# Sign-folded Winograd block products with add-only weight sums, and residual addition by accumulating DMA in the down projection

A Trainium2 kernel in Tile, reviewed for correctness before it was run.

## The reference

~~~python
import jax, jax.numpy as jnp
from jax import lax
import numpy as np
D_MODEL = 1024
BATCH = 1
SEQ = 1024
DEPTH = 1
CHUNK = 64
RET_HEADS = 4
RET_DK = 128
RET_DV = 256
RET_QK_WIDTH = RET_HEADS * RET_DK
RET_V_WIDTH = RET_HEADS * RET_DV
LRU_WIDTH = 1024
LRU_BLOCKS = 4
LRU_BLOCK = LRU_WIDTH // LRU_BLOCKS
LRU_CONV = 4
LRU_C = 8.0
LRU_MIN_RAD = 0.9
LRU_MAX_RAD = 0.999
D_FF = 3 * D_MODEL
FFN_CONV = 3
ROPE_BASE = 10000.0
RMS_EPS = 1e-6
GN_EPS = 1e-6
IN_SIZES = (RET_QK_WIDTH, RET_QK_WIDTH, RET_V_WIDTH, RET_V_WIDTH,
            LRU_WIDTH, LRU_WIDTH, D_MODEL, D_MODEL)
D_IN = sum(IN_SIZES)
SPLIT_POINTS = tuple(sum(IN_SIZES[:i + 1]) for i in range(len(IN_SIZES) - 1))
kernel_name = "chunk_causal_retention_rglru_gated_hybrid"
def rms_norm(x, w):
    x32 = x.astype(jnp.float32)
    y = x32 * lax.rsqrt(jnp.mean(x32 * x32, axis=-1, keepdims=True) + RMS_EPS)
    return (y * w.astype(jnp.float32)).astype(x.dtype)
def causal_depthwise_conv(x, w, b):
    k_width, channels = w.shape
    y = lax.conv_general_dilated(
        x, w[:, None, :].astype(x.dtype), window_strides=(1,),
        padding=[(k_width - 1, 0)], dimension_numbers=("NWC", "WIO", "NWC"),
        feature_group_count=channels)
    return y + b.astype(x.dtype)
def rotary(x, positions):
    half = x.shape[-1] // 2
    inv_freq = ROPE_BASE ** (-jnp.arange(half, dtype=jnp.float32) / half)
    ang = positions.astype(jnp.float32)[..., None] * inv_freq
    cos = jnp.cos(ang)[:, :, None, :]
    sin = jnp.sin(ang)[:, :, None, :]
    x32 = x.astype(jnp.float32)
    x1, x2 = x32[..., :half], x32[..., half:]
    return jnp.concatenate([x1 * cos - x2 * sin, x1 * sin + x2 * cos], axis=-1).astype(x.dtype)
def chunkwise_retention(q, k, v):
    bsz, seq, heads, dk = q.shape
    dv = v.shape[-1]
    n_chunks = seq // CHUNK
    log_gamma = jnp.log1p(-jnp.power(2.0, -5.0 - jnp.arange(heads, dtype=jnp.float32)))
    idx = jnp.arange(CHUNK, dtype=jnp.float32)
    dist = jnp.abs(idx[:, None] - idx[None, :])
    intra_decay = jnp.exp(log_gamma[:, None, None] * dist)
    q_decay = jnp.exp(log_gamma[:, None] * (idx + 1.0))
    k_decay = jnp.exp(log_gamma[:, None] * (CHUNK - 1.0 - idx))
    chunk_decay = jnp.exp(log_gamma * CHUNK)
    def to_chunks(t):
        return t.astype(jnp.float32).reshape(bsz, n_chunks, CHUNK, heads, -1).transpose(1, 0, 3, 2, 4)
    qc, kc, vc = to_chunks(q), to_chunks(k), to_chunks(v)
    def step(state, inp):
        qi, ki, vi = inp
        scores = jnp.einsum("bhid,bhjd->bhij", qi, ki) * intra_decay
        out = (jnp.einsum("bhij,bhjv->bhiv", scores, vi)
               + jnp.einsum("bhid,bhdv->bhiv", qi * q_decay[:, :, None], state))
        state = (state * chunk_decay[:, None, None]
                 + jnp.einsum("bhjd,bhjv->bhdv", ki * k_decay[:, :, None], vi))
        return state, out
    state0 = jnp.zeros((bsz, heads, dk, dv), jnp.float32)
    _, out = lax.scan(step, state0, (qc, kc, vc))
    return out.transpose(1, 0, 3, 2, 4).reshape(bsz, seq, heads, dv)
def head_group_norm(o, w):
    bsz, seq, heads, dv = o.shape
    mu = jnp.mean(o, axis=-1, keepdims=True)
    var = jnp.mean(jnp.square(o - mu), axis=-1, keepdims=True)
    y = (o - mu) * lax.rsqrt(var + GN_EPS)
    return y.reshape(bsz, seq, heads * dv) * w.astype(jnp.float32)
def _linear_recurrence_combine(e1, e2):
    a1, b1 = e1
    a2, b2 = e2
    return a1 * a2, a2 * b1 + b2
def rg_lru(x, w_r, b_r, w_i, b_i, lam):
    bsz, seq, width = x.shape
    x32 = x.astype(jnp.float32)
    xb = x32.reshape(bsz, seq, LRU_BLOCKS, LRU_BLOCK)
    r = jax.nn.sigmoid(jnp.einsum("bsni,nij->bsnj", xb, w_r.astype(jnp.float32))
                       + b_r.astype(jnp.float32)).reshape(bsz, seq, width)
    i = jax.nn.sigmoid(jnp.einsum("bsni,nij->bsnj", xb, w_i.astype(jnp.float32))
                       + b_i.astype(jnp.float32)).reshape(bsz, seq, width)
    log_a = -LRU_C * r * jax.nn.softplus(-lam.astype(jnp.float32))
    a = jnp.exp(log_a)
    b = jnp.sqrt(-jnp.expm1(2.0 * log_a)) * (i * x32)
    _, h = lax.associative_scan(_linear_recurrence_combine, (a, b), axis=1)
    return h
def setup_inputs(seed: int = 0) -> dict:
    key = jax.random.key(seed)
    ks = jax.random.split(key, 24)
    def nrm(k, shape, scale):
        return jax.random.normal(k, shape, jnp.float32) * scale
    def gain(k, shape):
        return 1.0 + 0.02 * jax.random.normal(k, shape, jnp.float32)
    x = jax.random.normal(ks[0], (BATCH, SEQ, D_MODEL), jnp.float32)
    start = jax.random.randint(ks[1], (BATCH, 1), 0, 64) * CHUNK
    positions = (start + jnp.arange(SEQ)[None, :]).astype(jnp.int32)
    u = jax.random.uniform(ks[12], (DEPTH, LRU_WIDTH), jnp.float32,
                           LRU_MIN_RAD ** 2, LRU_MAX_RAD ** 2)
    a0 = jnp.sqrt(u)
    lru_lambda = jnp.log(a0) - jnp.log1p(-a0)
    return {
        "x": x,
        "positions": positions,
        "norm1_w": gain(ks[2], (DEPTH, D_MODEL)),
        "w_in": nrm(ks[3], (DEPTH, D_MODEL, D_IN), D_MODEL ** -0.5),
        "merge_gate_b": nrm(ks[4], (DEPTH, 2, D_MODEL), 0.02),
        "ret_gn_w": gain(ks[5], (DEPTH, RET_V_WIDTH)),
        "w_ret_o": nrm(ks[6], (DEPTH, RET_V_WIDTH, D_MODEL), RET_V_WIDTH ** -0.5),
        "lru_conv_w": nrm(ks[7], (DEPTH, LRU_CONV, LRU_WIDTH), LRU_CONV ** -0.5),
        "lru_conv_b": nrm(ks[8], (DEPTH, LRU_WIDTH), 0.02),
        "lru_w_r": nrm(ks[9], (DEPTH, LRU_BLOCKS, LRU_BLOCK, LRU_BLOCK), LRU_BLOCK ** -0.5),
        "lru_b_r": nrm(ks[10], (DEPTH, LRU_BLOCKS, LRU_BLOCK), 0.02),
        "lru_w_i": nrm(ks[11], (DEPTH, LRU_BLOCKS, LRU_BLOCK, LRU_BLOCK), LRU_BLOCK ** -0.5),
        "lru_b_i": nrm(ks[13], (DEPTH, LRU_BLOCKS, LRU_BLOCK), 0.02),
        "lru_lambda": lru_lambda,
        "w_lru_o": nrm(ks[14], (DEPTH, LRU_WIDTH, D_MODEL), LRU_WIDTH ** -0.5),
        "w_out": nrm(ks[15], (DEPTH, D_MODEL, D_MODEL), D_MODEL ** -0.5),
        "norm2_w": gain(ks[16], (DEPTH, D_MODEL)),
        "ffn_w_up": nrm(ks[17], (DEPTH, D_MODEL, 2 * D_FF), D_MODEL ** -0.5),
        "ffn_conv_w": nrm(ks[18], (DEPTH, FFN_CONV, D_FF), FFN_CONV ** -0.5),
        "ffn_conv_b": nrm(ks[19], (DEPTH, D_FF), 0.02),
        "ffn_w_down": nrm(ks[20], (DEPTH, D_FF, D_MODEL), D_FF ** -0.5),
        "norm_f_w": gain(ks[21], (D_MODEL,)),
    }
def reference(x, positions, norm1_w, w_in, merge_gate_b, ret_gn_w, w_ret_o,
              lru_conv_w, lru_conv_b, lru_w_r, lru_b_r, lru_w_i, lru_b_i, lru_lambda,
              w_lru_o, w_out, norm2_w, ffn_w_up, ffn_conv_w, ffn_conv_b, ffn_w_down,
              norm_f_w):
    bsz, seq, _ = x.shape
    for l in range(DEPTH):
        h = rms_norm(x, norm1_w[l])
        proj = h @ w_in[l]
        q, k, v, g_ret, x_lru, y_lru, gate_ret, gate_lru = jnp.split(proj, SPLIT_POINTS, axis=-1)
        q = rotary(q.reshape(bsz, seq, RET_HEADS, RET_DK), positions)
        k = rotary(k.reshape(bsz, seq, RET_HEADS, RET_DK), positions) * (RET_DK ** -0.5)
        o = chunkwise_retention(q, k, v.reshape(bsz, seq, RET_HEADS, RET_DV))
        o = head_group_norm(o, ret_gn_w[l])
        y_a = (o * jax.nn.silu(g_ret.astype(jnp.float32))).astype(x.dtype) @ w_ret_o[l]
        xc = causal_depthwise_conv(x_lru, lru_conv_w[l], lru_conv_b[l])
        hl = rg_lru(xc, lru_w_r[l], lru_b_r[l], lru_w_i[l], lru_b_i[l], lru_lambda[l])
        y_b = (hl * jax.nn.gelu(y_lru.astype(jnp.float32))).astype(x.dtype) @ w_lru_o[l]
        mix = (jax.nn.sigmoid(gate_ret + merge_gate_b[l, 0]) * y_a
               + jax.nn.sigmoid(gate_lru + merge_gate_b[l, 1]) * y_b)
        x = x + mix @ w_out[l]
        h = rms_norm(x, norm2_w[l])
        up = h @ ffn_w_up[l]
        gate, val = jnp.split(up, [D_FF], axis=-1)
        gate = causal_depthwise_conv(gate, ffn_conv_w[l], ffn_conv_b[l])
        x = x + (jax.nn.gelu(gate) * val) @ ffn_w_down[l]
    return rms_norm(x, norm_f_w)
_drawn_inputs = setup_inputs
def setup_inputs(seed=0):
    import zlib
    import numpy as np
    out = dict(_drawn_inputs(seed))
    spreads = {}
    factors = {'norm1_w': 3.523,
     'merge_gate_b': 8.0,
     'ret_gn_w': 7.903,
     'lru_conv_b': 9.326,
     'lru_b_r': 52.314,
     'lru_b_i': 39.811,
     'norm2_w': 12.268,
     'ffn_conv_b': 17.492,
     'norm_f_w': 7.543}
    for name, (base, spread) in spreads.items():
        noise = np.random.default_rng([zlib.crc32(name.encode()), seed]).standard_normal(out[name].shape)
        drawn = base * np.exp(spread * noise) if base else spread * noise
        out[name] = __import__('jax').numpy.asarray(drawn.astype(out[name].dtype))
    for name, factor in factors.items():
        out[name] = (out[name] * factor).astype(out[name].dtype)
    return out
~~~

## The kernel before

This version passed the check below.

Parts that the change does not touch are left out, as marked.

~~~python
import heapq
import math
import sys
from collections import deque
from contextlib import contextmanager
import numpy as np
import concourse.bass as bass
import concourse.tile as tile
from concourse import mybir
from concourse._compat import with_exitstack
F32 = mybir.dt.float32
F32R = mybir.dt.float32r
I32 = mybir.dt.int32
AF = mybir.ActivationFunctionType
ALU = mybir.AluOpType
P = 128
D = 1024
T = 1024
KT = 8
TH = 512
FF = 3072
HEADS = 4
EPS = 1e-6
_PARAMS = [
# ... lines 25 to 28 left out
PCOL = {}
# ... lines 30 to 33 left out
NPAR = _n
C_INVF, C_KDEC, C_GEPS, C_MASK, C_ID = 0, 1, 5, 9, 9 + 512
NCONST = 9 + 512 + 128
def _consts():
    c = np.zeros((P, NCONST), np.float64)
    c[:, C_INVF] = np.tile((10000.0 ** (-(np.arange(64) / 64.0))).astype(np.float32), 2)
# ... lines 40 to 54 left out
def _bits(x, n):
# ... lines 56 to 59 left out
    return math.trunc(x * s) / s
def _turn_pieces(scale):
    from fractions import Fraction
    pi = Fraction(314159265358979323846264338327950288419716939937510, 10 ** 50)
# ... lines 64 to 72 left out
class VT:
    __slots__ = ("kind", "shape", "dt", "acc", "real", "slot", "left", "plan", "end", "name", "whole", "tracked")
    def __init__(self, kind, shape, dt, name):
        self.kind, self.shape, self.dt, self.name = kind, shape, dt, name
        self.acc = []
# ... lines 78 to 81 left out
class Fixed:
    __slots__ = ("real", "shape", "acc", "tracked", "whole", "kind", "dt")
    def __init__(self, real, shape, tracked=True):
        self.real, self.shape, self.tracked = real, tuple(shape), tracked
        self.acc = []
        self.whole = False
        self.kind = self.dt = None
class Ref:
    __slots__ = ("base", "ops", "shape", "box", "dims")
    def __init__(self, base, ops=(), shape=None, box=None, dims=()):
        self.base, self.ops = base, ops
        self.shape = tuple(base.shape) if shape is None else shape
# ... lines 94 to 112 left out
    def bitcast(self, dt):
        return Ref(self.base, self.ops + (("bitcast", dt),), self.shape, self.box or ())
    def rearrange(self, pat, **kw):
        return Ref(self.base, self.ops + (("rearrange", pat, kw),), self.shape, self.box or ())
    def to_broadcast(self, shape):
# ... lines 118 to 147 left out
TABLES = {AF.Gelu_apprx_tanh: "gelu", AF.Sigmoid: "sig", AF.Tanh: "exp", AF.Exp: "exp", AF.Sqrt: "sqrt",
          AF.Silu: "silu", AF.Sin: "silu"}
class Engine:
    def __init__(self, prog, name):
        self.prog, self.name = prog, name
    def __getattr__(self, how):
        def call(*args, **kw):
            return self.prog.add(self, how, args, kw, sys._getframe(1).f_lineno)
        return call
class Prog:
    CAP = {"u": 0, "sm": 0, "g": 0, "a": 0}
    def __init__(self):
        self.ops = []
        self.t = self.BEGIN
# ... lines 162 to 164 left out
        self.floor = -1e9
    def add(self, eng, how, args, kw, line):
        o = Op()
        o.i, o.eng, o.how, o.args, o.kw = len(self.ops), eng.name, how, args, kw
# ... lines 169 to 207 left out
    def cost(self, o, how, n, outs, ins, args, kw):
# ... lines 209 to 217 left out
        elif o.eng == "DVE":
# ... lines 219 to 222 left out
            elif how == "tensor_tensor_scan":
                c = 2 * n / 0.96
            elif how in ("bn_stats", "bn_aggr"):
                c = max(r.n for r in ins) / 0.96
            else:
                c = n / 0.96
            o.occ, o.lat = c + (125 if scal else 70), c + (250 if scal else 195)
            if "accum_out" in kw:
                o.occ += 130
                o.lat += 130
            o.occ += 25
        elif o.eng == "ACT":
            c = n / 1.2
            func = args[2] if how == "activation" else None
            o.tab = TABLES.get(func)
            extra = (60 if scal else 0) + (20 if func is not None else 0)
            o.occ, o.lat = c + (52 if ps else 95) + extra, c + (195 if ps else 230) + extra
            if "accum_out" in kw:
                o.occ += 150
                o.lat += 200
            o.occ += 20
        elif how == "dma_start":
            size = math.prod(args[0].shape) * 4
            o.dma = size
            o.occ = 420 if o.eng == "SP" else 800
            o.lat = 2700
        else:
            o.occ, o.lat = n * 2.0 + 100, n * 2.0 + 200
    def plan(self):
        ops = self.ops
        asap = [0.0] * len(ops)
        for o in ops:
            t = o.pos if o.eng == "PE" and not o.side else 0.0
            for q, l in o.pred:
                t = max(t, asap[q.i] + l)
            asap[o.i] = t
        left = [len(o.succ) for o in ops]
        le = [1e18] * len(ops)
        heap = []
        back = {"DVE": 1e18, "ACT": 1e18, "SP": 1e18, "POOL": 1e18}
        def push(o):
            latest = le[o.i]
            if o.eng == "PE" and not o.side:
                latest = o.pos
            else:
                if not o.succ:
                    latest = min(latest, max(asap[o.i], o.pos) + (o.slack or 6000.0))
                if any(isinstance(a, Ref) and a.psum for a in o.args[1:]):
                    latest = min(latest, max(asap[o.i], o.pos) + (o.slack or 1000.0))
# ... lines 272 to 277 left out
        while heap:
# ... lines 279 to 284 left out
            for q, l in o.pred:
                le[q.i] = min(le[q.i], latest - l)
                left[q.i] -= 1
                if left[q.i] == 0:
                    push(q)
    def run(self, caps):
        best = None
        for _ in range(int(self.ROUNDS)):
# ... lines 293 to 316 left out
    def forward(self, caps):
# ... lines 318 to 324 left out
        STEP = 500.0
# ... lines 326 to 332 left out
        for o in ops:
            for v in o.uses:
                s, e = vts.get(v, (1e18, -1e18))
                vts[v] = (min(s, o.ls), max(e, o.ls + o.lat))
                v.left += 1
        for v, (s, e) in vts.items():
            v.plan, v.end = s, e
            if v.kind == "u":
                occ[bin_(s):bin_(e) + 1] += 1
        free = {k: [(0.0, i) for i in range(n)] for k, n in caps.items()}
        hold = {}
        nleft = [len(o.pred) for o in ops]
        ready = {"DVE": [], "ACT": [], "SP": [], "POOL": [], "PE": []}
        main = deque(o for o in ops if o.eng == "PE" and not o.side)
        soon = {e: [] for e in ready}
        for o in ops:
            o.ready = 0.0
            if nleft[o.i] == 0 and not (o.eng == "PE" and not o.side):
                heapq.heappush(soon[o.eng], (0.0, o.i))
        clock = {e: 0.0 for e in ready}
        dma_free = 0.0
        tab = None
        order = []
        slip = 0.0
        CAPU = caps["u"]
        events = []
        n = 0
        heapq.heappush(events, 0.0)
        last = -1.0
        def logical(t):
            return min(t - slip, main[0].pos + 500.0) if main else t - slip
        def can(o, t):
            need = [v for v in o.uses if v.slot is None]
            for v in need:
                f = free[v.kind]
                if not f or f[0][0] > t:
                    return False
                if v.kind == "u":
                    now = logical(t)
                    if now < v.plan:
                        if now < v.plan - (self.FETCH if o.dma else self.EARLY) or len(f) <= self.SPARE:
                            return False
                        a, b = bin_(now), bin_(v.plan)
                        if b > a and occ[a:b].max() + len(need) > CAPU - self.SPARE:
                            return False
            return True
        def start(o, t):
            nonlocal dma_free, tab, slip, n
            o.start = t
            lat, oc = o.lat, o.occ
            if o.eng == "ACT" and o.tab and o.tab != tab:
                tab = o.tab
                lat += 1290
                oc += 1290
            if o.dma:
                arrive = max(t + 700, dma_free)
                dma_free = arrive + o.dma / 262144 * self.TILE
                lat = max(dma_free + 900 - t, 2300.0)
            clock[o.eng] = t + oc
            done = t + lat
            order.append(o)
            n += 1
            o.allocs = [v for v in o.uses if v.slot is None]
            for v in o.allocs:
                _, v.slot = heapq.heappop(free[v.kind])
                if v.kind == "u":
                    now = logical(t)
                    if now < v.plan:
                        occ[bin_(now):bin_(v.plan)] += 1
            for v in o.uses:
                v.left -= 1
                hold[v] = max(hold.get(v, 0.0), done)
                if v.left == 0:
                    heapq.heappush(free[v.kind], (hold[v] + 60, v.slot))
                    heapq.heappush(events, hold[v] + 60)
                    if v.kind == "u":
                        now = logical(hold[v] + 60)
                        if now < v.end:
                            occ[bin_(now) + 1:bin_(v.end) + 1] -= 1
            for q, l in o.succ:
                q.ready = max(q.ready, t + l + lat - o.lat)
# ... lines 414 to 470 left out
    EAGER = 3000.0
    EARLY = 30000.0
    FETCH = 20000.0
    ROUNDS = 1
    BEGIN = 5000.0
    TILE = 800.0
    SPARE = 2
    SWITCH = 6000.0
    LOOK = 12
    def emit(self, engines, make):
        at = {}
        for o in self.order:
            if o.line not in at:
                at[o.line] = eval(compile("\n" * (o.line - 1) + "lambda f, a, k: f(*a, **k)", __file__, "eval"))
            for v in o.allocs:
                v.real = make(v)
            real = engines[o.eng]
            args = [a.ap() if isinstance(a, Ref) else a for a in o.args]
            kw = {k: a.ap() if isinstance(a, Ref) else a for k, a in o.kw.items()}
            at[o.line](getattr(real, o.how), args, kw)
SMALL = (("par", (P, NPAR)), ("cst", (P, NCONST)), ("st", (P, 16)), ("nst", (P, 5, 8)), ("lt", (P, 2, 8)),
         ("tails", (P, 2, 4)), ("state0", (P, 256)), ("state1", (P, 256)), ("bst", (P, 4, 6)),
         ("mv", (P, 4, 2)), ("rs", (P, 3, 4)))
SPILL = (("og", (KT, P, T)), ("u", (KT, P, T)), ("y", (KT, P, T)), ("sg", (2, KT, P, T)), ("t1", (KT, P, T)),
         ("x1", (T, D)), ("td", (3, 4, 4, P, TH)), ("to", (2, 4, 4, P, TH)), ("ff", (3, 8, 2, P, 4, P)))
PASSES = ((0, 0), (0, 1), (1, 0))
ORD_T = ("A11", "A12", "A21", "A22")
CAPS = {"u": 100, "sm": 4, "g": 6, "a": 2}
STD_L = 4
STD_U = 2
STD_W = 4
STD_RO = 1
STD_LO = 0
RATE = 2.5
SLACK = 45000.0
SEQ = "g g g g y0 y1 h0 x0 y2 h1 x1 g y3 h2 x2 g h3 x3 g g"
class Job:
    def __init__(self, src, op, emit, post=None, fast=True, pre=None, fetch=None, js=(0, 1, 2, 3)):
        self.src, self.op, self.emit, self.post = src, op, emit, post
        self.fast, self.pre, self.fetch = fast, pre, fetch
        self.js = js
def record(prog, fx):
    V, S, G, PE, SY = (Engine(prog, n) for n in ("DVE", "ACT", "POOL", "PE", "SP"))
    ST = SY
    par, cst, st, nst, lt, tails = (fx[n] for n in ("par", "cst", "st", "nst", "lt", "tails"))
    rst, bst, mv, rs = fx["rst"], fx["bst"], fx["mv"], fx["rs"]
    og_d, u_d, y_d, sg_d, t1_d, x1_d, td_d, to_d, ff_d = (
        fx[n] for n in ("og_d", "u_d", "y_d", "sg_d", "t1_d", "x1_d", "td_d", "to_d", "ff_d"))
    x, positions, normf, w_in, w_ro, w_lo, w_out, w_up, w_dn, w_gate, out, xt = (
        fx[n] for n in ("x", "positions", "normf", "w_in", "w_ro", "w_lo", "w_out", "w_up", "w_dn", "w_gate", "out", "xt"))
    ident = cst[:, C_ID:C_ID + P]
    def get(name, dt=F32):
# ... lines 523 to 525 left out
    def bank(kind="g"):
        return Ref(VT(kind, (P, TH), F32, kind))
    def pc(name, i):
        return par[:, PCOL[name] + i:PCOL[name] + i + 1]
    @contextmanager
    def within(slack, side=False):
        was = prog.slack, prog.side
        prog.slack, prog.side = slack, side
        yield
        prog.slack, prog.side = was
    def split(src, name):
        hi, lo = get(name + "h", F32R), get(name + "l", F32R)
        S.copy(hi, src)
        V.tensor_sub(lo, src, hi.bitcast(F32))
        return hi, lo
    def blocks(jb):
        raw, blk = {}, {}
        def load(nm):
            if nm not in raw:
                t = get("wr")
                SY.dma_start(t, jb.src(int(nm[1]) - 1, int(nm[2]) - 1))
                raw[nm] = t
            return raw[nm]
        def block(nm):
            if nm in blk:
                return blk[nm]
            if not jb.fast or nm in ("A11", "A12", "A22"):
                s = load(nm)
            elif nm == "S1":
                s = raw["s"] = get("ws")
                V.tensor_add(s, load("A21"), load("A22"))
            elif nm == "S2":
                s = raw["s"]
                V.tensor_sub(s, s, raw["A11"])
            elif nm == "S3":
                s = raw["A11"]
                V.tensor_sub(s, s, raw["A21"])
            else:
                s = raw["s"]
                V.tensor_sub(s, raw["A12"], s)
            blk[nm] = split(s, "w")
            return blk[nm]
        return block
    back = deque()
    def advance(budget):
        budget *= max(1, len(back))
        while back and budget > 0:
            prog.floor = 60000.0
            with within(SLACK, True):
                c = next(back[0], None)
            prog.floor = -1e9
            if c is None:
                back.popleft()
            else:
# ... lines 580 to 583 left out
    def mm_std(group):
        made = [blocks(jb) for jb in group]
        for h in range(2):
            for jb, block in zip(group, made):
# ... lines 588 to 597 left out
                for m in range(2):
                    with within(3000.0):
                        jb.emit(m, h, ps[m], None)
                if h == 1:
                    after(jb)
    def mm_fast(jb, op):
        block = blocks(jb)
        X, Y, Z = bank(), bank(), bank()
        def prod(ps, an, bn, first):
            w = block(an)
            n = 0
            for j in jb.js:
                c = slice(128 * j, 128 * j + 128)
                o = op[bn, j]
                for a, b in PASSES:
                    PE.matmul(ps, w[a][:, c], o[b], start=first and n == 0, stop=n == 11,
                              skip_group_check=True)
                    n += 1
            advance(RATE)
        def keep(ps):
            u = get("pk")
            with within(1200.0):
                S.copy(u, ps)
            return u
        def more(u, m, c):
            if jb.pre is not None and (m, c) in jb.pre:
                with within(3000.0):
                    V.tensor_add(u, u, jb.fetch(m, c))
        def total(u, ps, m, c):
            with within(1200.0):
                V.tensor_add(u, ps, u)
            with within(3000.0):
                jb.emit(m, c, u, u)
        prod(X, "A11", "B11", True)
        s1 = keep(X)
        more(s1, 0, 0)
        prod(Z, "S1", "T1", True)
        z = keep(Z)
        more(z, 1, 1)
        prod(X, "S2", "T2", False)
        u2 = keep(X)
        more(u2, 0, 1)
        prod(Y, "A12", "B21", True)
        total(s1, Y, 0, 0)
        prod(X, "S3", "T3", False)
        total(z, X, 1, 1)
        prod(Z, "S4", "B22", False)
        total(u2, Z, 0, 1)
        prod(X, "A22", "T4", False)
        with within(1500.0):
            jb.emit(1, 0, X, None)
    def after(jb):
        g = jb.post() if jb.post is not None else None
        if g is not None:
            back.append(g)
    def run(jobs):
        jobs = deque(jobs)
        while jobs:
            jb = jobs.popleft()
            if jb.fast:
                mm_fast(jb, jb.op)
                after(jb)
                continue
            group = [jb]
            while jobs and not jobs[0].fast and jobs[0].op is jb.op:
                group.append(jobs.popleft())
            mm_std(group)
    def pair_src(w, i):
        return lambda m, kh: w[i, 2 * m + kh]
    def rstd_of(dst, var, tmp):
        S.activation(tmp, var, AF.Sqrt)
        V.reciprocal(dst, tmp)
        V.tensor_mul(tmp, dst, dst)
        V.tensor_mul(tmp, tmp, var)
        V.tensor_scalar(tmp, tmp, -0.5, 1.5, ALU.mult, ALU.add)
        V.tensor_mul(dst, dst, tmp)
    def sums_of(fetch, dst, j):
        b = {(kh, c): fetch(f"B{kh + 1}{c + 1}", j) for kh in range(2) for c in range(2)}
        yield 1.0
        t = get("ds")
        V.tensor_sub(t, b[0, 1], b[0, 0])
        SY.dma_start(dst[0, j], t)
        yield 1.0
        V.tensor_sub(b[0, 1], b[1, 1], b[0, 1])
        SY.dma_start(dst[2, j], b[0, 1])
        yield 1.0
        V.tensor_sub(b[1, 1], b[1, 1], t)
        SY.dma_start(dst[1, j], b[1, 1])
        yield 1.0
        V.tensor_sub(b[1, 0], b[1, 0], b[1, 1])
        SY.dma_start(dst[3, j], b[1, 0])
        yield 1.0
    def sums_from(op, src):
        for i in range(4):
            for j in range(4):
                t = get("td")
                SY.dma_start(t, src[i, j])
                op[f"T{i + 1}", j] = split(t, "b")
    def tsets(op, fetch):
        for j in range(4):
            b11, b12, b21, b22 = (fetch(n, j) for n in ("B11", "B12", "B21", "B22"))
            t1, t2 = get("ts"), get("ts")
            V.tensor_sub(t1, b12, b11)
            op["T1", j] = split(t1, "b")
            V.tensor_sub(t2, b22, t1)
            op["T2", j] = split(t2, "b")
            V.tensor_sub(b12, b22, b12)
            op["T3", j] = split(b12, "b")
            V.tensor_sub(t2, b21, t2)
            op["T4", j] = split(t2, "b")
    rrow = {}
    def rows_of(r, side):
        one = sm()
        V.memset(one, 1.0)
        for h in range(2):
            with within(1000.0, side):
                row = bank()
                for t in range(4):
                    dg = sm()
                    V.tensor_scalar(dg, ident, r[:, 4 * h + t:4 * h + t + 1], None, ALU.mult)
                    PE.matmul(row[:, 128 * t:128 * t + 128], one, dg, start=True, stop=True)
                rrow[h] = get("row")
                S.copy(rrow[h], row)
    def start_transposed():
        raw = {}
        for h in range(2):
            for k in range(KT):
                t = raw[k, h] = get("xc")
                SY.dma_start(t, xt[k, :, TH * h:TH * h + TH])
                hi, lo = get("hh", F32R), get("hl", F32R)
                S.activation(hi, t, AF.Copy, scale=pc("norm1_w", k))
# ... lines 729 to 774 left out
    def rotary_tables():
        MAGIC = 12582912.0
# ... lines 777 to 782 left out
        V.tensor_scalar(ang, ang, cst[:, C_INVF:C_INVF + 1], None, ALU.mult)
        def rnd(dst, src, scale=1.0):
            V.tensor_scalar(dst, src, scale, MAGIC, ALU.mult, ALU.add)
            V.tensor_scalar(dst, dst, -MAGIC, None, ALU.add)
# ... lines 787 to 820 left out
        for z in (ang, r):
            V.tensor_scalar(z, z, lim, -lim, ALU.min, ALU.max)
        S.activation(a, ang, AF.Sin)
        S.activation(f, r, AF.Sin)
        V.tensor_scalar(m, a, -1.0, None, ALU.mult)
        for hf in range(2):
            c, s = get("cos"), get("sin")
            src = slice(64 * hf, 64 * hf + 64)
            SY.dma_start(c[0:64, :], f[src, :])
            SY.dma_start(c[64:128, :], f[src, :])
            SY.dma_start(s[0:64, :], m[src, :])
            SY.dma_start(s[64:128, :], a[src, :])
            rot["c", hf], rot["s", hf] = c, s
    xl = {}
    def emit_to(d, name, func=None):
        def emit(m, h, src, unit):
            t = get(name) if unit is None else unit
            if func is not None:
                S.activation(t, src, func)
            elif unit is None:
                S.copy(t, src)
            d[m, h] = t
        return emit
    def emit_y(n):
        def emit(m, h, src, unit):
            t = get("y") if unit is None else unit
            S.activation(t, src, AF.Gelu_apprx_tanh)
            ST.dma_start(y_d[2 * n + m, :, TH * h:TH * h + TH], t)
        return emit
    def lru_block(n, xl):
        wg = []
        for g in range(2):
            wr = get("wgr")
            SY.dma_start(wr, w_gate[n, g])
            wg.append(split(wr, "wg"))
            yield 0.6
        carry = {}
        for h in range(2):
            xc, xs = [], []
            for m in range(2):
                ch = 2 * n + m
                c = get("xc")
                src = xl[m, h]
                S.activation(c, src, AF.Identity, bias=pc("lru_conv_b", ch), scale=pc("lru_conv_w", 24 + ch))
                for s in (1, 2, 3):
                    yield 0.6
                    w = pc("lru_conv_w", 8 * (3 - s) + ch)
                    V.scalar_tensor_tensor(c[:, s:], src[:, :TH - s], w, c[:, s:], ALU.mult, ALU.add)
                    if h == 1:
# ... lines 870 to 945 left out
    def retention_head(hd, qk, vv):
        cur = 0
        mask = cst[:, C_MASK + 128 * hd:C_MASK + 128 * hd + 128]
        for h in range(2):
# ... lines 950 to 992 left out
            for b in range(4):
                o = ob[h, b // 2][:, 256 * (b % 2):256 * (b % 2) + 256]
                V.tensor_scalar(o, o, mv[:, b, 0:1], rs[:, 1, b:b + 1], ALU.subtract, ALU.mult)
                yield 0.3
    def ret_out(hd, gg):
        for h in range(2):
            for m in range(2):
# ... lines 1000 to 1002 left out
                    PE.transpose(ps[:, 128 * b:128 * b + 128], ob[h, b // 2][:, c0:c0 + 128], ident)
                g = gg[m, h]
                V.scalar_tensor_tensor(g, ps, pc("ret_gn_w", 2 * hd + m), g, ALU.mult, ALU.mult)
                ST.dma_start(og_d[2 * hd + m, :, TH * h:TH * h + TH], g)
                yield 0.8
        if hd >= 2:
            for j in (2 * hd - 4, 2 * hd - 3):
                yield from sums_of(from_dram(og_d), to_d[0], j)
    def emit_gate(which, n, scaled):
        def emit(m, h, src, unit):
            t = get("sg") if unit is None else unit
            if scaled:
                S.copy(t, src)
                V.tensor_mul(t, t, rrow[h])
                src = t
            S.activation(t, src, AF.Sigmoid, bias=pc("merge_gate_b", 8 * which + 2 * n + m))
            ST.dma_start(sg_d[which, 2 * n + m, :, TH * h:TH * h + TH], t)
        return emit
    def operand(op, fetch):
        for n in ("B11", "B21", "B12", "B22"):
            for j in range(4):
                op[n, j] = split(fetch(n, j), "b")
    def from_dram(src):
        def fetch(n, j):
            t = get("bf")
            h = int(n[2]) - 1
            SY.dma_start(t, src[4 * (int(n[1]) - 1) + j, :, TH * h:TH * h + TH])
            return t
        return fetch
    og, u = {}, {}
    mixf = {}
    def from_sg(w, n):
        def fetch(m, h):
            t = get("sgl")
            SY.dma_start(t, sg_d[w, 2 * n + m, :, TH * h:TH * h + TH])
            return t
        return fetch
    def from_sg_t1(n):
        def fetch(m, h):
            t = get("t1l")
            SY.dma_start(t, t1_d[2 * n + m, :, TH * h:TH * h + TH])
            return from_sg(1, n)(m, h), t
        return fetch
    def emit_ret_o(n):
        def emit(m, h, ps, unit):
            t = ojobs[n].fetch(m, h)
            V.tensor_mul(t, ps, t)
            ST.dma_start(t1_d[2 * n + m, :, TH * h:TH * h + TH], t)
        return emit
    def emit_lru_o(n):
        def emit(m, h, ps, unit):
            g, t = ojobs[4 + n].fetch(m, h)
            V.tensor_mul(g, ps, g)
            V.tensor_add(t, t, g)
            mixf[2 * n + m, h] = t
        return emit
    jobs = []
    def add(i, emit, post=None):
        fast = len(jobs) >= STD_L
        jobs.append(Job(pair_src(w_in, i), h1 if fast else h1u, emit, post, fast=fast))
    gates = [(w, n) for n in range(4) for w in range(2)]
    for what in SEQ.split():
        if what == "g":
            w, n = gates.pop(0)
            add(20 + 4 * w + n, emit_gate(w, n, len(jobs) < STD_L))
        elif what[0] == "y":
            n = int(what[1])
            add(2 * n + 1, emit_y(n))
        elif what[0] == "x":
            n = int(what[1])
            add(2 * n, emit_to(xl, "xl"), lambda n=n: lru_block(n, dict(xl)))
        else:
            hd = int(what[1])
            base = 8 + 3 * hd
            add(base, emit_to(qk, "qk"), lambda hd=hd: rotary_head(hd, dict(qk)))
            add(base + 1, emit_to(vv, "vv"), lambda hd=hd: retention_head(hd, dict(qk), dict(vv)))
            add(base + 2, emit_to(gg, "gg", AF.Silu), lambda hd=hd: ret_out(hd, dict(gg)))
    def start_tables():
        prog.floor = 60000.0
        lru_constants()
        prog.floor = -1e9
        return rotary_tables()
    jobs[STD_L - 1].post = start_tables
    ojobs = [Job(pair_src(w_ro, n), og, emit_ret_o(n), fast=n >= STD_RO, fetch=from_sg(0, n)) for n in range(4)]
    ojobs += [Job(pair_src(w_lo, n), u, emit_lru_o(n), fast=n >= STD_LO, fetch=from_sg_t1(n))
              for n in range(4)]
    V.memset(st, 1.0)
    S.activation(st[:, 0:1], st[:, 1:2], AF.Sqrt)
    SY.dma_start(par, fx["params"])
    SY.dma_start(cst, fx["consts"])
    start_transposed()
    run(jobs)
    drain()
    operand(og, from_dram(og_d))
    sums_from(og, to_d[0])
    run(ojobs[:4])
    operand(u, from_dram(u_d))
    sums_from(u, to_d[1])
    run(ojobs[4:])
    h2, keep2 = {}, {}
    x1t = {}
    def emit_out(n):
        def emit(m, h, ps, unit):
            ch = 2 * n + m
            t = get("x1t")
            SY.dma_start(t, xt[ch, :, TH * h:TH * h + TH])
            V.tensor_add(t, ps, t)
            x1t[ch, h] = t
        return emit
    def turn(t, ch0, nch, part, sums):
        ps = bank("a")
        for i in range(nch):
            PE.transpose(ps[:, 128 * i:128 * i + 128], x1t[ch0 + i, t // 4][:, 128 * (t % 4):128 * (t % 4) + 128],
                         ident)
        o = get("x1s")
        S.copy(o[:, :128 * nch], ps[:, :128 * nch])
        SY.dma_start(x1_d[128 * t:128 * t + 128, 128 * ch0:128 * ch0 + 128 * nch], o[:, :128 * nch])
        S.activation(ps[:, :128 * nch], ps[:, :128 * nch], AF.Square, accum_out=sums[:, part, t:t + 1])
    def out_post(n):
        def fn():
            if n == 1:
# ... lines 1124 to 1126 left out
        return fn
    def turns(ch0, nch, part):
        for t in range(8):
            turn(t, ch0, nch, part, nst)
            yield 0.9
    def channel_major():
        mop, mf = {}, {}
        for k in range(KT):
            for h in range(2):
                mf[f"B{k // 4 + 1}{h + 1}", k % 4] = mixf[k, h]
        for n in ("B11", "B21", "B22", "B12")[:4 if STD_W else 3]:
            for j in range(4):
                mop[n, j] = split(mf[n, j], "b")
        if STD_W < 4:
            tsets(mop, lambda n, j: mf[n, j])
        run([Job(pair_src(w_out, n), mop, emit_out(n), out_post(n), fast=n >= STD_W, js=(0, 1, 3, 2))
             for n in range(4)])
        drain()
        for h in range(2):
            for t in range(4 * h, 4 * h + 4):
                with within(300.0, True):
                    turn(t, 6, 2, 2, nst)
            with within(300.0, True):
                a, b, c = (nst[:, i, 4 * h:4 * h + 4] for i in range(3))
                v, r = nst[:, 3, 4 * h:4 * h + 4], nst[:, 4, 4 * h:4 * h + 4]
# ... lines 1152 to 1154 left out
                rstd_of(r, v, a)
        rows_of(nst[:, 4, :], True)
        for h in range(2):
            for k in range(KT):
                t = x1t[k, h]
                V.scalar_tensor_tensor(t, t, pc("norm2_w", k), rrow[h], ALU.mult, ALU.mult)
                n = f"B{k // 4 + 1}{h + 1}"
                keep2[n, k % 4] = t
                h2[n, k % 4] = split(t, "h")
    channel_major()
    gvs = [{} for _ in range(FF // P)]
    def post_ff(i):
        gv = gvs[i]
        g, kh, kk = i // 8, (i % 8) // 4, i % 4
        for h in range(2):
# ... lines 1170 to 1172 left out
            for s in (1, 2):
                w = pc("ffn_conv_w", 24 * (2 - s) + i)
                V.scalar_tensor_tensor(c[:, s:], src[:, :TH - s], w, c[:, s:], ALU.mult, ALU.add)
                if h == 1:
                    V.scalar_tensor_tensor(c[:, :s], gv[0, 0][:, TH - s:], w, c[:, :s], ALU.mult, ALU.add)
            S.activation(c, c, AF.Gelu_apprx_tanh)
            V.tensor_mul(c, c, gv[1, h])
            ST.dma_start(ff_d[g, 4 * h:4 * h + 4, kh, :, kk, :].rearrange("t p c -> p t c"),
                         c.rearrange("p (t c) -> p t c", t=4))
    def down_of(g):
        def fetch(n, j):
            t = get("dw")
            kh, c = int(n[1]) - 1, int(n[2]) - 1
            SY.dma_start(t, w_dn[8 * g + 4 * kh + j, :, TH * c:TH * c + TH])
            return t
        return fetch
    tsets(h2, lambda n, j: keep2[n, j])
    NF = FF // P
    dop = [{} for _ in range(3)]
    def up_post(i):
        def fn():
            with within(6000.0):
                post_ff(i)
            return sums_of(down_of(i // 8), td_d[i // 8], i % 8 // 2) if i % 2 == 0 else None
        return fn
    run([Job(pair_src(w_up, i), h2, emit_to(gvs[i], "gv"), up_post(i), fast=i >= STD_U) for i in range(NF)])
    drain()
    nf, fin = [], {}
    def x1_at(t, m, c):
        r0 = 512 * m + 128 * t
        return x1_d[r0:r0 + 128, TH * c:TH * c + TH]
    def from_x1(t):
        def fetch(m, c):
            acc = get("x1")
            SY.dma_start(acc, x1_at(t, m, c))
            return acc
        return fetch
    def emit_down(g, t):
        def emit(m, c, src, unit):
            if unit is not None:
                acc = unit
            else:
                acc = djobs[4 * g + t].fetch(m, c)
                V.tensor_add(acc, src, acc)
            if g < 2:
                ST.dma_start(x1_at(t, m, c), acc)
                return
            fin[m, c] = acc
            square(m, c)
            if (m, 1 - c) in fin:
                final(t, m)
        return emit
    def square(m, c):
        j = bank("a")
        S.activation(j, fin[m, c], AF.Square, accum_out=nst[:, c, 2 + m:3 + m])
        V.tensor_mul(fin[m, c], fin[m, c], nf[c])
    def final(t, m):
# ... lines 1230 to 1233 left out
        r0 = 512 * m + 128 * t
        for c in range(2):
            o = fin.pop((m, c))
            if (m, c) == (0, 1):
                V.tensor_scalar(o, o, r, None, ALU.mult)
            else:
                S.activation(o, o, AF.Copy, scale=r)
            SY.dma_start(out[r0:r0 + 128, TH * c:TH * c + TH], o)
    djobs = [Job(lambda m, kh, t=t, g=g: ff_d[g, 4 * m + t, kh].rearrange("p k c -> p (k c)"), dop[g],
                 emit_down(g, t), pre=((0, 0), (0, 1), (1, 1)), fetch=from_x1(t))
             for g in range(3) for t in range(4)]
    for g in range(3):
        operand(dop[g], down_of(g))
        sums_from(dop[g], td_d[g])
        if g == 2:
            for c in range(2):
                t = get("nf")
                SY.dma_start(t, normf[:, TH * c:TH * c + TH].to_broadcast((P, TH)))
                nf.append(t)
        run(djobs[4 * g:4 * g + 4])
@with_exitstack
def tile_trunk_layer(ctx, tc, x, positions, params, consts, normf, w_in, w_ro, w_lo,
                     w_out, w_up, w_dn, w_gate, xt, out):
    nc = tc.nc
    pool = ctx.enter_context(tc.tile_pool(name="sb", bufs=1))
    pps = ctx.enter_context(tc.tile_pool(name="ps", bufs=1, space=bass.MemoryType.PSUM))
    pdr = ctx.enter_context(tc.tile_pool(name="dr", bufs=1, space=bass.MemoryType.DRAM))
    fx = {}
    for n, shape in SMALL:
        fx[n] = Ref(Fixed(pool.tile(list(shape), F32, tag=n, name=n), shape))
    fx["rst"] = [fx.pop("state0"), fx.pop("state1")]
    for n, shape in SPILL:
        fx[n + "_d"] = Ref(Fixed(pdr.tile(list(shape), F32, tag=n, name=n + "_d"), shape))
# ... lines 1267 to 1274 left out
    def make(v):
        count[v.name] = count.get(v.name, 0) + 1
        p = pps if v.whole else pool
        return p.tile(list(v.shape), v.dt, tag=f"{v.kind}{v.slot}", name=f"{v.name}_{count[v.name]}")
# ... lines 1279 to 1315 left out
def kernel(**inputs):
# ... lines 1317 to 1320 left out
    args = {n: nc.dram_tensor(n, v.shape, mybir.dt.from_np(v.dtype), kind="ExternalInput").ap()
            for n, v in arrays.items()}
    y = nc.dram_tensor("out", (T, D), F32, kind="ExternalOutput").ap()
# ... lines 1324 to 1328 left out
~~~

## The change

The seven-product block multiplication is re-signed so that every weight-side combination is a plain addition. The sums can then be formed either on the vector engine or by an accumulating DMA from the GpSimd queue. The activation-side sums take the compensating signs, the lower output row comes out negated, and each consumer undoes that with a scale of -1 or a subtraction. The weight accumulation switches stay at 0, while `PRE_ACC = 1` lets the down projection add its stored residual straight into the kept partial product by DMA, saving a load tile and a vector add.

~~~diff
--- before.py
+++ after.py
@@ -242,11 +242,11 @@
                 o.lat += 200
             o.occ += 20
         elif how == "dma_start":
             size = math.prod(args[0].shape) * 4
-            o.dma = size
-            o.occ = 420 if o.eng == "SP" else 800
-            o.lat = 2700
+            o.dma = size * (2 if "accum_op" in kw else 1)
+            o.occ = 420 if o.eng == "SP" else 1000
+            o.lat = 2700 if "accum_op" not in kw else 4500
         else:
             o.occ, o.lat = n * 2.0 + 100, n * 2.0 + 200
     def plan(self):
         ops = self.ops
@@ -349,9 +349,9 @@
             o.ready = 0.0
             if nleft[o.i] == 0 and not (o.eng == "PE" and not o.side):
                 heapq.heappush(soon[o.eng], (0.0, o.i))
         clock = {e: 0.0 for e in ready}
-        dma_free = 0.0
+        dma_free = acc_free = 0.0
         tab = None
         order = []
         slip = 0.0
         CAPU = caps["u"]
@@ -376,19 +376,24 @@
                         if b > a and occ[a:b].max() + len(need) > CAPU - self.SPARE:
                             return False
             return True
         def start(o, t):
-            nonlocal dma_free, tab, slip, n
+            nonlocal dma_free, acc_free, tab, slip, n
             o.start = t
             lat, oc = o.lat, o.occ
             if o.eng == "ACT" and o.tab and o.tab != tab:
                 tab = o.tab
                 lat += 1290
                 oc += 1290
             if o.dma:
-                arrive = max(t + 700, dma_free)
-                dma_free = arrive + o.dma / 262144 * self.TILE
-                lat = max(dma_free + 900 - t, 2300.0)
+                cost = o.dma / 262144 * self.TILE
+                if o.eng == "POOL":
+                    acc_free = max(t + 1000, acc_free) + cost * (2 if dma_free > t + 700 else 1)
+                    dma_free = max(t + 700, dma_free) + cost
+                    lat = max(acc_free + 900 - t, 3000.0)
+                else:
+                    dma_free = max(t + 700, dma_free) + cost
+                    lat = max(dma_free + 900 - t, 2300.0)
             clock[o.eng] = t + oc
             done = t + lat
             order.append(o)
             n += 1
@@ -501,15 +506,21 @@
 STD_W = 4
 STD_RO = 1
 STD_LO = 0
 RATE = 2.5
+ACC_IN = 0
+ACC_UP = 0
+ACC_DN = 0
+ACC_O = 0
+PRE_ACC = 1
 SLACK = 45000.0
 SEQ = "g g g g y0 y1 h0 x0 y2 h1 x1 g y3 h2 x2 g h3 x3 g g"
 class Job:
-    def __init__(self, src, op, emit, post=None, fast=True, pre=None, fetch=None, js=(0, 1, 2, 3)):
+    def __init__(self, src, op, emit, post=None, fast=True, pre=None, fetch=None, js=(0, 1, 2, 3), acc=0,
+                 where=None):
         self.src, self.op, self.emit, self.post = src, op, emit, post
         self.fast, self.pre, self.fetch = fast, pre, fetch
-        self.js = js
+        self.js, self.acc, self.where = js, acc, where
 def record(prog, fx):
     V, S, G, PE, SY = (Engine(prog, n) for n in ("DVE", "ACT", "POOL", "PE", "SP"))
     ST = SY
     par, cst, st, nst, lt, tails = (fx[n] for n in ("par", "cst", "st", "nst", "lt", "tails"))
@@ -542,28 +553,38 @@
         raw, blk = {}, {}
         def load(nm):
             if nm not in raw:
                 t = get("wr")
-                SY.dma_start(t, jb.src(int(nm[1]) - 1, int(nm[2]) - 1))
+                SY.dma_start(t, part(nm))
                 raw[nm] = t
             return raw[nm]
+        def part(nm):
+            return jb.src(int(nm[1]) - 1, int(nm[2]) - 1)
+        def plus(t, nm):
+            G.dma_start(t, part(nm), accum_op=ALU.add)
+            return t
         def block(nm):
             if nm in blk:
                 return blk[nm]
-            if not jb.fast or nm in ("A11", "A12", "A22"):
+            if nm[0] == "A":
                 s = load(nm)
+            elif nm == "S3":
+                if jb.acc > 0:
+                    s = plus(raw["A11"], "A21")
+                else:
+                    s = raw["A11"]
+                    V.tensor_add(s, s, raw["A21"])
             elif nm == "S1":
-                s = raw["s"] = get("ws")
-                V.tensor_add(s, load("A21"), load("A22"))
-            elif nm == "S2":
-                s = raw["s"]
-                V.tensor_sub(s, s, raw["A11"])
-            elif nm == "S3":
-                s = raw["A11"]
-                V.tensor_sub(s, s, raw["A21"])
+                if jb.acc > 0:
+                    s = raw["s"] = plus(load("A21"), "A22")
+                else:
+                    s = raw["s"] = get("ws")
+                    V.tensor_add(s, load("A21"), load("A22"))
+            elif jb.acc > 1:
+                s = plus(raw["s"], {"S2": "A11", "S4": "A12"}[nm])
             else:
                 s = raw["s"]
-                V.tensor_sub(s, raw["A12"], s)
+                V.tensor_add(s, s, raw[{"S2": "A11", "S4": "A12"}[nm]])
             blk[nm] = split(s, "w")
             return blk[nm]
         return block
     back = deque()
@@ -613,27 +634,31 @@
                     PE.matmul(ps, w[a][:, c], o[b], start=first and n == 0, stop=n == 11,
                               skip_group_check=True)
                     n += 1
             advance(RATE)
-        def keep(ps):
+        def keep(ps, scale=1.0):
             u = get("pk")
             with within(1200.0):
-                S.copy(u, ps)
+                S.activation(u, ps, AF.Copy, scale=scale)
             return u
         def more(u, m, c):
             if jb.pre is not None and (m, c) in jb.pre:
+                if jb.where is not None:
+                    with within(3000.0):
+                        G.dma_start(u, jb.where(m, c), accum_op=ALU.add)
+                    return
                 with within(3000.0):
                     V.tensor_add(u, u, jb.fetch(m, c))
         def total(u, ps, m, c):
             with within(1200.0):
-                V.tensor_add(u, ps, u)
+                (V.tensor_sub if m else V.tensor_add)(u, u, ps)
             with within(3000.0):
                 jb.emit(m, c, u, u)
         prod(X, "A11", "B11", True)
         s1 = keep(X)
         more(s1, 0, 0)
         prod(Z, "S1", "T1", True)
-        z = keep(Z)
+        z = keep(Z, -1.0)
         more(z, 1, 1)
         prod(X, "S2", "T2", False)
         u2 = keep(X)
         more(u2, 0, 1)
@@ -644,9 +669,9 @@
         prod(Z, "S4", "B22", False)
         total(u2, Z, 0, 1)
         prod(X, "A22", "T4", False)
         with within(1500.0):
-            jb.emit(1, 0, X, None)
+            jb.emit(1, 0, X, None, -1.0)
     def after(jb):
         g = jb.post() if jb.post is not None else None
         if g is not None:
             back.append(g)
@@ -674,18 +699,18 @@
     def sums_of(fetch, dst, j):
         b = {(kh, c): fetch(f"B{kh + 1}{c + 1}", j) for kh in range(2) for c in range(2)}
         yield 1.0
         t = get("ds")
-        V.tensor_sub(t, b[0, 1], b[0, 0])
+        V.tensor_sub(t, b[0, 0], b[0, 1])
         SY.dma_start(dst[0, j], t)
         yield 1.0
         V.tensor_sub(b[0, 1], b[1, 1], b[0, 1])
         SY.dma_start(dst[2, j], b[0, 1])
         yield 1.0
-        V.tensor_sub(b[1, 1], b[1, 1], t)
+        V.scalar_tensor_tensor(b[1, 1], t, -1.0, b[1, 1], ALU.mult, ALU.subtract)
         SY.dma_start(dst[1, j], b[1, 1])
         yield 1.0
-        V.tensor_sub(b[1, 0], b[1, 0], b[1, 1])
+        V.scalar_tensor_tensor(b[1, 0], b[1, 1], -1.0, b[1, 0], ALU.mult, ALU.subtract)
         SY.dma_start(dst[3, j], b[1, 0])
         yield 1.0
     def sums_from(op, src):
         for i in range(4):
@@ -696,15 +721,15 @@
     def tsets(op, fetch):
         for j in range(4):
             b11, b12, b21, b22 = (fetch(n, j) for n in ("B11", "B12", "B21", "B22"))
             t1, t2 = get("ts"), get("ts")
-            V.tensor_sub(t1, b12, b11)
+            V.tensor_sub(t1, b11, b12)
             op["T1", j] = split(t1, "b")
-            V.tensor_sub(t2, b22, t1)
+            V.scalar_tensor_tensor(t2, t1, -1.0, b22, ALU.mult, ALU.subtract)
             op["T2", j] = split(t2, "b")
             V.tensor_sub(b12, b22, b12)
             op["T3", j] = split(b12, "b")
-            V.tensor_sub(t2, b21, t2)
+            V.scalar_tensor_tensor(t2, t2, -1.0, b21, ALU.mult, ALU.subtract)
             op["T4", j] = split(t2, "b")
     rrow = {}
     def rows_of(r, side):
         one = sm()
@@ -832,20 +857,20 @@
             SY.dma_start(s[64:128, :], a[src, :])
             rot["c", hf], rot["s", hf] = c, s
     xl = {}
     def emit_to(d, name, func=None):
-        def emit(m, h, src, unit):
+        def emit(m, h, src, unit, sign=1.0):
             t = get(name) if unit is None else unit
             if func is not None:
-                S.activation(t, src, func)
+                S.activation(t, src, func, scale=sign)
             elif unit is None:
-                S.copy(t, src)
+                S.activation(t, src, AF.Copy, scale=sign)
             d[m, h] = t
         return emit
     def emit_y(n):
-        def emit(m, h, src, unit):
+        def emit(m, h, src, unit, sign=1.0):
             t = get("y") if unit is None else unit
-            S.activation(t, src, AF.Gelu_apprx_tanh)
+            S.activation(t, src, AF.Gelu_apprx_tanh, scale=sign)
             ST.dma_start(y_d[2 * n + m, :, TH * h:TH * h + TH], t)
         return emit
     def lru_block(n, xl):
         wg = []
@@ -1008,15 +1033,15 @@
         if hd >= 2:
             for j in (2 * hd - 4, 2 * hd - 3):
                 yield from sums_of(from_dram(og_d), to_d[0], j)
     def emit_gate(which, n, scaled):
-        def emit(m, h, src, unit):
+        def emit(m, h, src, unit, sign=1.0):
             t = get("sg") if unit is None else unit
             if scaled:
                 S.copy(t, src)
                 V.tensor_mul(t, t, rrow[h])
                 src = t
-            S.activation(t, src, AF.Sigmoid, bias=pc("merge_gate_b", 8 * which + 2 * n + m))
+            S.activation(t, src, AF.Sigmoid, bias=pc("merge_gate_b", 8 * which + 2 * n + m), scale=sign)
             ST.dma_start(sg_d[which, 2 * n + m, :, TH * h:TH * h + TH], t)
         return emit
     def operand(op, fetch):
         for n in ("B11", "B21", "B12", "B22"):
@@ -1042,25 +1067,30 @@
             t = get("t1l")
             SY.dma_start(t, t1_d[2 * n + m, :, TH * h:TH * h + TH])
             return from_sg(1, n)(m, h), t
         return fetch
+    def times(t, ps, sign):
+        if sign > 0:
+            V.tensor_mul(t, ps, t)
+        else:
+            V.scalar_tensor_tensor(t, ps, sign, t, ALU.mult, ALU.mult)
     def emit_ret_o(n):
-        def emit(m, h, ps, unit):
+        def emit(m, h, ps, unit, sign=1.0):
             t = ojobs[n].fetch(m, h)
-            V.tensor_mul(t, ps, t)
+            times(t, ps, sign)
             ST.dma_start(t1_d[2 * n + m, :, TH * h:TH * h + TH], t)
         return emit
     def emit_lru_o(n):
-        def emit(m, h, ps, unit):
+        def emit(m, h, ps, unit, sign=1.0):
             g, t = ojobs[4 + n].fetch(m, h)
-            V.tensor_mul(g, ps, g)
+            times(g, ps, sign)
             V.tensor_add(t, t, g)
             mixf[2 * n + m, h] = t
         return emit
     jobs = []
     def add(i, emit, post=None):
         fast = len(jobs) >= STD_L
-        jobs.append(Job(pair_src(w_in, i), h1 if fast else h1u, emit, post, fast=fast))
+        jobs.append(Job(pair_src(w_in, i), h1 if fast else h1u, emit, post, fast=fast, acc=ACC_IN))
     gates = [(w, n) for n in range(4) for w in range(2)]
     for what in SEQ.split():
         if what == "g":
             w, n = gates.pop(0)
@@ -1082,10 +1112,10 @@
         lru_constants()
         prog.floor = -1e9
         return rotary_tables()
     jobs[STD_L - 1].post = start_tables
-    ojobs = [Job(pair_src(w_ro, n), og, emit_ret_o(n), fast=n >= STD_RO, fetch=from_sg(0, n)) for n in range(4)]
-    ojobs += [Job(pair_src(w_lo, n), u, emit_lru_o(n), fast=n >= STD_LO, fetch=from_sg_t1(n))
+    ojobs = [Job(pair_src(w_ro, n), og, emit_ret_o(n), fast=n >= STD_RO, acc=ACC_O, fetch=from_sg(0, n)) for n in range(4)]
+    ojobs += [Job(pair_src(w_lo, n), u, emit_lru_o(n), fast=n >= STD_LO, acc=ACC_O, fetch=from_sg_t1(n))
               for n in range(4)]
     V.memset(st, 1.0)
     S.activation(st[:, 0:1], st[:, 1:2], AF.Sqrt)
     SY.dma_start(par, fx["params"])
@@ -1101,13 +1131,13 @@
     run(ojobs[4:])
     h2, keep2 = {}, {}
     x1t = {}
     def emit_out(n):
-        def emit(m, h, ps, unit):
+        def emit(m, h, ps, unit, sign=1.0):
             ch = 2 * n + m
             t = get("x1t")
             SY.dma_start(t, xt[ch, :, TH * h:TH * h + TH])
-            V.tensor_add(t, ps, t)
+            (V.tensor_add if sign > 0 else V.tensor_sub)(t, t, ps)
             x1t[ch, h] = t
         return emit
     def turn(t, ch0, nch, part, sums):
         ps = bank("a")
@@ -1138,9 +1168,9 @@
             for j in range(4):
                 mop[n, j] = split(mf[n, j], "b")
         if STD_W < 4:
             tsets(mop, lambda n, j: mf[n, j])
-        run([Job(pair_src(w_out, n), mop, emit_out(n), out_post(n), fast=n >= STD_W, js=(0, 1, 3, 2))
+        run([Job(pair_src(w_out, n), mop, emit_out(n), out_post(n), fast=n >= STD_W, acc=ACC_O, js=(0, 1, 3, 2))
              for n in range(4)])
         drain()
         for h in range(2):
             for t in range(4 * h, 4 * h + 4):
@@ -1194,9 +1224,9 @@
             with within(6000.0):
                 post_ff(i)
             return sums_of(down_of(i // 8), td_d[i // 8], i % 8 // 2) if i % 2 == 0 else None
         return fn
-    run([Job(pair_src(w_up, i), h2, emit_to(gvs[i], "gv"), up_post(i), fast=i >= STD_U) for i in range(NF)])
+    run([Job(pair_src(w_up, i), h2, emit_to(gvs[i], "gv"), up_post(i), fast=i >= STD_U, acc=ACC_UP) for i in range(NF)])
     drain()
     nf, fin = [], {}
     def x1_at(t, m, c):
         r0 = 512 * m + 128 * t
@@ -1207,14 +1237,14 @@
             SY.dma_start(acc, x1_at(t, m, c))
             return acc
         return fetch
     def emit_down(g, t):
-        def emit(m, c, src, unit):
+        def emit(m, c, src, unit, sign=1.0):
             if unit is not None:
                 acc = unit
             else:
                 acc = djobs[4 * g + t].fetch(m, c)
-                V.tensor_add(acc, src, acc)
+                (V.tensor_add if sign > 0 else V.tensor_sub)(acc, acc, src)
             if g < 2:
                 ST.dma_start(x1_at(t, m, c), acc)
                 return
             fin[m, c] = acc
@@ -1239,9 +1269,10 @@
             else:
                 S.activation(o, o, AF.Copy, scale=r)
             SY.dma_start(out[r0:r0 + 128, TH * c:TH * c + TH], o)
     djobs = [Job(lambda m, kh, t=t, g=g: ff_d[g, 4 * m + t, kh].rearrange("p k c -> p (k c)"), dop[g],
-                 emit_down(g, t), pre=((0, 0), (0, 1), (1, 1)), fetch=from_x1(t))
+                 emit_down(g, t), pre=((0, 0), (0, 1), (1, 1)), fetch=from_x1(t), acc=ACC_DN,
+                 where=(lambda m, c, t=t: x1_at(t, m, c)) if PRE_ACC else None)
              for g in range(3) for t in range(4)]
     for g in range(3):
         operand(dop[g], down_of(g))
         sums_from(dop[g], td_d[g])
~~~

## The check

The check is the build for the chip, then a run in the instruction-level simulator with its race detector on. The run must end, and the outputs must be finite and agree with the reference within bounds. The ways it can end:

A. it passes
B. a data race: two accesses to the same memory (SBUF, PSUM or DRAM) that nothing orders, a PSUM bank conflict among them
C. a semaphore race: a wait that different increments can meet, or an increment or clear that is not ordered with a wait and can change what the wait sees
D. deadlock or hang: instructions wait on each other for ever, whether the build finds the cycle, the simulator stops, or the run times out
E. NaN or inf turns up in an output or on the way
F. wrong values: finite, but they differ from the reference by more than the check allows
G. a read of memory that was never written or still holds another tile's data, or an access out of bounds
H. the build refuses the kernel: no space, an operand or instruction that the hardware rules do not allow, or a check of the builder such as low-precision accumulation
I. the chip stops the program with an error

## The review, before the run

**Signs.** This is the largest risk, so it is worked out in full. The weight sums are now S1' = A21+A22, S2' = S1'+A11, S3' = A11+A21 and S4' = S2'+A12. These are the old sums for a matrix whose lower row is negated, with S1 and S2 themselves negated.

The activation side gives T1' = B11-B12 = -T1 and T2' = -T1'-B22 = -T2. T3' = B22-B12 is unchanged, and T4' = -T2'-B21 = -T4. So S1'T1', S2'T2', S3'T3', S4'B22 and A22·T4' are the right products for the negated-lower-row matrix. C11 and C12 come out right, and C21 and C22 come out negated.

- C22: `z = keep(Z, -1.0)` is -P5. The residual is added after the negation, and `total(z, X, 1, 1)` subtracts X, giving the residual plus the wanted block.
- C21: `jb.emit(1, 0, X, None, -1.0)`. Every emitter takes `sign`:
  - Activations use `scale=sign`, and the sigmoid's bias is added after the scale.
  - `times` multiplies by -1 in `scalar_tensor_tensor`.
  - `emit_out` and `emit_down` subtract in the order `t - ps`.
- C11 and C12 use the `tensor_add` branch because m = 0.
- `mm_std` calls `emit` with four arguments, so sign is 1. It uses raw A and B blocks only.

`sums_of` and `tsets` agree with each other. In both, `(t * -1) - b` is the operand order that the existing convolution calls use. The in-place updates keep T1 in its own tile until T2 has been formed.

**Weight tiles.** The trip order is A11, S1, S2, A12, S3, S4, A22. S2 reads `raw["A11"]` before S3 overwrites it. A11 has already been split by then. S3 reads an untouched A21, because with `acc` 0 S1 has its own `ws` tile. S4 reads `raw["A12"]`, loaded two steps earlier. The `plus` paths are never taken, since all four weight switches are 0.

**Accumulating DMA.** There are 3 groups × 4 jobs × 3 blocks = 36 transfers of [128, 512] fp32.
- Destination `u`: ScalarE writes it in `keep`, the DMA then writes it, and VectorE reads it in `total`. These are write-after-write and read-after-write on one tile, and the framework places semaphores for both. The read half of the accumulate is covered by the same first edge, so no unwritten bytes are read.
- Source `x1_d`: a tracked DRAM tile. Group g reads what group g-1 stored for the same `t, m, c`. The next store takes its data from `u`, so it already follows the accumulate.
- Queue and dtype: the transfer is issued from `G`, fp32 to fp32. The Trainium skill's DMA page allows accumulation only on the GpSimd software path, so this is the legal queue. No element is named twice.

**Space.** 100 tiles of 2 KiB, 2 KiB of `sm` and roughly 6 KB of small tiles come to just under 208 KiB. That leaves the 16 KiB of descriptor scratch the software path needs. The change adds no tag or slot.

**Scheduler.** For SP, the cost formula is the old one rewritten. `acc_free` is initialised and declared nonlocal. The new DMA allocates no slot. Operations are emitted in one simulated total order, so adding POOL operations gives no circular wait. `ready`, `clock` and `back` already have a POOL entry.

**PSUM.** Banks, start flags and accumulation order are unchanged. Each new VectorE form has at most one PSUM tensor input.

**Numerics.** Negations are exact. The fp32 additions have the same count and size as before.

**Least trust.** The omitted middle of `start_transposed` must build h1's T blocks through `tsets`. If it computed them inline with the old signs, the input projections would be wrong. `tsets` is generic, stands just above it and serves h2, so the shared helper is likely. Second is the omitted `Prog.add`, which must record the write-after-write edge on `u`. Any sane tracker does.

A 82%, B 3%, C 1%, D 3%, E 1%, F 6%, G 1%, H 3%, I 0%.

Forecast: A.

## The result

The version passed the check. It also gave the right result on a Trainium2 chip.

## Which parts matter

Each of these was run through the same check:

- the change without its part at lines 628 to 702 (from `V.tensor_add(u, ps, u)`) of the kernel before: gave wrong values ("output 0 (1, 1024, 1024): relative error 1.413e+00 (under 2e-2 is asked for); farthest at (0, 427, 664): -30.0305118560791 for 28.373868942260742")

## Why

The change moves minus signs between three places: the weight sums, the activation sums and the consumers. All three must agree.

**Weight and activation sums.** The weight sums are now S1 = A21+A22, S2 = S1+A11, S3 = A11+A21 and S4 = S2+A12. They are what the old scheme gives for a matrix whose lower row is negated, except that S1 and S2 are also negated. The T side absorbs this. `V.tensor_sub(t1, b11, b12)` gives -T1. `V.scalar_tensor_tensor(t2, t1, -1.0, b22, ALU.mult, ALU.subtract)` gives T1 - B22 = -T2. T3 is unchanged, and the last line gives T2 - B21 = -T4. So the upper output row comes out with its true sign and the lower row negated.

**Undoing the sign.** For C22, `keep(Z, -1.0)` stores -P5, the residual is added to that, and `total(z, X, 1, 1)` subtracts X. The residual is not negated, because it joins after the scale. For C21, `jb.emit(1, 0, X, None, -1.0)` reaches emitters that scale by `sign`, multiply by it in `times`, or compute `acc - src`. Missing any one of these would leave a block wrong. So would writing the subtraction as `src - acc`, or adding the residual before the scale. None of these single slips was run.

**The run with a part left out.** Lines 628 to 702 cover the body of `total`, the negated `keep`, the sign on the last `emit`, all of `sums_of`, and the T1 and T2 lines of `tsets`. Without them the weight sums keep their new signs. The T4 line of `tsets`, after line 702, also stays new. Of a fast job's four output blocks, only C11 = A11·B11 + A12·B21 is still formed rightly. For example, X gets +S2·T2 where the new weight sum needs -S2·T2. The check reported "relative error 1.413e+00", with -30.03 against 28.37 at the farthest point. A value near √2 is what an unrelated output of equal size would give, and the closing RMS norm keeps the sizes comparable. That reading is an inference.

**Weight tiles.** The trip order is A11, S1, S2, A12, S3, S4, A22. S3 adds into `raw["A11"]` only after S2 has read it and A11 has been split. S1 has its own tile, so A21 is intact when S3 reads it. All four weight switches are 0, so `plus` never runs.

**Accumulating DMA.** `G.dma_start(u, jb.where(m, c), accum_op=ALU.add)` runs 3 × 4 × 3 = 36 times. ScalarE writes `u`, the DMA reads and writes it, and `total` reads it. These are dependences on one tile, so the framework places the waits. The DRAM source was written by `turn` or by an earlier group. For groups 0 and 1 the next store to the same place takes its data from `u`, so it follows the accumulate. Group 2 does not store there. Issuing it from SP would not be legal: the Trainium skill's "DMA: Bandwidth & Descriptors" ties accumulation to the GpSimd path.

**Not settled.** No run removes the accumulating DMA, the scheduler terms or the later emitters alone. The paths behind `ACC_IN`, `ACC_UP`, `ACC_DN` and `ACC_O` are built in no run shown. How h1's T blocks are made is left out, though the pass is consistent with the new signs there.

## On a chip

The version also gave the right result on a Trainium2 chip. An accumulating DMA beside another access to the same bytes is a hazard there: the skill page "DMA: Bandwidth & Descriptors" says nothing holds the bytes between its read and its write, so another DMA's write landing in between is lost on trn2. In the code, `keep` writes `u` before the accumulate, and `total` and what `emit_down` does with `u` come after it, all as dependences on one tile. The chip run gave the right result, though nothing shown says how many times it was run.

## The review in hindsight

The review was right, at 82 percent for A. The deciding step was treating the new sums as the old scheme on "a matrix whose lower row is negated", then following both negated blocks to each consumer. It caught the point easiest to miss: the residual for C22 joins after the -1 scale. The run without lines 628 to 702 confirms that these signs carry the result.

It also traced the order in which the weight tiles are overwritten, and noted that `sums_of` and `tsets` agree.

One step is thinner than the rest. For the write-after-write edge on `u` it ends with "Any sane tracker does". Most lines of `Prog.add` are left out, so this could not be read, and the review did name it as its second least trusted place. The pass closes it for this kernel.

## What to carry to other kernels

When signs move between the two operands of a fast block multiplication, write out every product and every output block, then follow each negated block through all its consumers, including the residual. The run without one part shows that such a change with a part missing can end in finite but wrong values, which there were reported by the comparison of outputs. When an add is replaced by an accumulating DMA, check that it is issued from GpSimd and that every other access to its destination, before and after, is ordered with it.
